# A change to a kernel

A Trainium2 kernel in Tile. Each change is traced through the code before it is run; then its result is given, and at the end why.

## The inputs

From the reference program:

~~~python
D_MODEL = 1024
BATCH = 1
SEQ = 256
DEPTH = 2
DEC_BATCH = 8
DEC_SEQ = 16
PAST_LEN = 256
CHUNK = 64
HEAD_DIM = 64
N_MIXERS = 2
A_HEADS = 16
A_LEFT_CHUNKS = 8
A_REL_CLIP = 128
B_Q_HEADS = 16
B_KV_HEADS = 4
B_WINDOW = 128
B_LEFT_CHUNKS = B_WINDOW // CHUNK
D_FF = 2816
ROPE_THETA = 10000.0
LN_EPS = 1e-5
DEEPNORM_ALPHA = (2.0 * DEPTH) ** 0.25
DEEPNORM_BETA = (8.0 * DEPTH) ** -0.25
N_A_LAYERS = (DEPTH + 1) // 2
N_B_LAYERS = DEPTH // 2
kernel_name = "streaming_chunkband_sinkswa_macaron_step"
_drawn_inputs = setup_inputs
def setup_inputs(seed: int = 0) -> dict:
    key = jax.random.key(seed)
    ks = jax.random.split(key, 16)
    f32 = jnp.float32
    def nrm(k, shape, scale):
        return scale * jax.random.normal(k, shape, f32)
    la = min(A_LEFT_CHUNKS * CHUNK, PAST_LEN)
    lb = min(B_WINDOW, PAST_LEN)
    qkv_b_cols = (B_Q_HEADS + 2 * B_KV_HEADS) * HEAD_DIM
    return {
        "x_prompt": nrm(ks[0], (BATCH, SEQ, D_MODEL), 1.0),
        "x_sample": nrm(ks[1], (DEC_BATCH, DEC_SEQ, D_MODEL), 1.0),
        "cache_a_k": nrm(ks[2], (N_A_LAYERS, DEC_BATCH, la, A_HEADS, HEAD_DIM), 1.0),
        "cache_a_v": nrm(ks[3], (N_A_LAYERS, DEC_BATCH, la, A_HEADS, HEAD_DIM), 1.0),
        "cache_b_k": nrm(ks[4], (N_B_LAYERS, DEC_BATCH, lb, B_KV_HEADS, HEAD_DIM), 1.0),
        "cache_b_v": nrm(ks[5], (N_B_LAYERS, DEC_BATCH, lb, B_KV_HEADS, HEAD_DIM), 1.0),
        "ln_g": 1.0 + nrm(ks[6], (DEPTH, 3, D_MODEL), 0.02),
        "ln_b": nrm(ks[7], (DEPTH, 3, D_MODEL), 0.02),
        "w_ffn_in": nrm(ks[8], (DEPTH, 2, D_MODEL, 2 * D_FF), D_MODEL ** -0.5),
        "w_ffn_down": nrm(ks[9], (DEPTH, 2, D_FF, D_MODEL), DEEPNORM_BETA * D_FF ** -0.5),
        "w_qkv_a": nrm(ks[10], (N_A_LAYERS, D_MODEL, 3 * A_HEADS * HEAD_DIM), D_MODEL ** -0.5),
        "w_o_a": nrm(ks[11], (N_A_LAYERS, A_HEADS * HEAD_DIM, D_MODEL),
                     DEEPNORM_BETA * (A_HEADS * HEAD_DIM) ** -0.5),
        "rel_bias_a": nrm(ks[12], (N_A_LAYERS, A_HEADS, 2 * A_REL_CLIP + 1), 0.5),
        "w_qkv_b": nrm(ks[13], (N_B_LAYERS, D_MODEL, qkv_b_cols), D_MODEL ** -0.5),
        "w_o_b": nrm(ks[14], (N_B_LAYERS, B_Q_HEADS * HEAD_DIM, D_MODEL),
                     DEEPNORM_BETA * (B_Q_HEADS * HEAD_DIM) ** -0.5),
        "sinks_b": nrm(ks[15], (N_B_LAYERS, B_Q_HEADS), 1.0),
    }
def setup_inputs(seed=0):
    import zlib
    import numpy as np
    out = dict(_drawn_inputs(seed))
    spreads = {}
    factors = {'sinks_b': 8.0}
    for name, (base, spread) in spreads.items():
        noise = np.random.default_rng([zlib.crc32(name.encode()), seed]).standard_normal(out[name].shape)
        drawn = base * np.exp(spread * noise) if base else spread * noise
        out[name] = __import__('jax').numpy.asarray(drawn.astype(out[name].dtype))
    for name, factor in factors.items():
        out[name] = (out[name] * factor).astype(out[name].dtype)
    return out
~~~

## The kernel

This version passes the check below. Parts that the changes do not touch are left out, as marked.

~~~python
import math
from contextlib import ExitStack
import numpy as np
import concourse.bass as bass
import concourse.tile as tile
from concourse import mybir
from concourse.masks import make_identity
from concourse._compat import with_exitstack
F32 = mybir.dt.float32
F32R = mybir.dt.float32r
AF = mybir.ActivationFunctionType
ALU = mybir.AluOpType
AX = mybir.AxisListType
PSUM = bass.MemoryType.PSUM
P = 128
D = 1024
KC = D // P
T = 384
NT = T // P
SEQ = 256
DB, DS = 8, 16
PAST = 256
HD = 64
# ... lines 24 to 30 stand in the diff
WINB = 128
ALPHA = 4.0 ** 0.25
EPS = 1e-5
SCALE = HD ** -0.5
NEG = -3.0e38
WARM = 2
@with_exitstack
def encoder_step(ctx, tc, a, o):
    nc = tc.nc
    const = ctx.enter_context(tc.tile_pool(name="const", bufs=1))
    xp = ctx.enter_context(tc.tile_pool(name="xp", bufs=1))
    gp = ctx.enter_context(tc.tile_pool(name="gp", bufs=1))
    stp = ctx.enter_context(tc.tile_pool(name="stp", bufs=4))
    wr = ctx.enter_context(tc.tile_pool(name="wr", bufs=3))
    ps = ctx.enter_context(tc.tile_pool(name="ps", bufs=8, space=PSUM))
    ident = const.tile([P, P], F32, name="ident")
    make_identity(nc, ident)
    mhalf = const.tile([P, 1], F32, name="mhalf")
    nc.gpsimd.memset(mhalf, -0.5)
# ... lines 50 to 70 stand in the diff
                    w = slice(c.start * P, c.stop * P)
                    nc.sync.dma_start(raw[:, w], a["w_first"][k, :, w])
                split(xTf[:, k].rearrange("p (t q) -> p t q", q=P), xh[:, :, k], xl[:, :, k])
# ... lines 74 to 104 stand in the diff
        nc.gpsimd.dma_start(gb[:, 1, :], a["ln_b"][layer, n].partition_broadcast(P))
        return gb
    def to_xT(t):
        for h in range(2):
            pt = bank()
            for j in range(4):
                nc.tensor.transpose(
                    out=pt[:, j * P:(j + 1) * P],
                    in_=x[:, t, (4 * h + j) * P:(4 * h + j + 1) * P],
                    identity=ident,
                )
            split(
                pt.rearrange("p (j q) -> p j q", q=P),
# ... lines 118 to 123 stand in the diff
        for h in range(2):
            sl = slice(h * 512, (h + 1) * 512)
            nc.vector.scalar_tensor_tensor(
                z[:, sl], z[:, sl], alpha, acc[h], op0=ALU.mult, op1=ALU.add
            )
            nc.vector.bn_stats(st[:, h, :], z[:, sl])
        mv = stp.tile([P, 2], F32, name="mv")
        nc.vector.bn_aggr(mv, st.rearrange("p a b -> p (a b)"))
        ve = stp.tile([P, 1], F32, name="ve")
        nc.vector.tensor_scalar(ve, mv[:, 1:2], eps, None, op0=ALU.add)
        rstd = stp.tile([P, 1], F32, name="rstd")
        nc.gpsimd.tensor_tensor(rstd, ve, mhalf, op=ALU.pow)
        for h in range(2):
            sl = slice(h * 512, (h + 1) * 512)
            nc.vector.scalar_tensor_tensor(
                z[:, sl], z[:, sl], mv[:, 0:1], gb[:, 0, sl], op0=ALU.subtract, op1=ALU.mult
            )
            if final and t < NT - 1 and h:
                nc.scalar.mul(z[:, sl], z[:, sl], rstd)
                nc.gpsimd.tensor_tensor(z[:, sl], z[:, sl], gb[:, 1, sl], op=ALU.add)
            else:
                nc.vector.scalar_tensor_tensor(
                    z[:, sl], z[:, sl], rstd, gb[:, 1, sl], op0=ALU.mult, op1=ALU.add
                )
            if final:
                nc.sync.dma_start(o["y"][t, :, sl], z[:, sl])
        if not final:
            pending.append(t)
    pending = []
# ... lines 153 to 172 stand in the diff
            def gated(hf, gate, up, name):
                sg = tp.tile(list(hf.shape), F32, name=name)
                nc.scalar.activation(sg, gate, AF.Silu)
                nc.vector.tensor_tensor(hf, sg, up, op=ALU.mult)
            def in_chunk(j):
# ... lines 178 to 200 stand in the diff
                    q = slice(t * P, (t + 1) * P)
                    pt = bank()
                    for j in range(2):
                        nc.tensor.transpose(out=pt[:, j * P:(j + 1) * P], in_=hf[:, j, :], identity=ident)
                    with tc.high_priority(offset=30):
                        for j in range(2):
                            split(pt[:, j * P:(j + 1) * P], hs[j][0][:, q], hs[j][1][:, q])
                last = None
                for t in range(NT):
                    flush(t)
                    pk = bank()
                    pv = pk.rearrange("p (s f) -> p s f", s=4)
# ... lines 213 to 223 stand in the diff
                    if last:
                        turn(*last)
                    last = t, hf
                for wn in ws:
                    W.done(wn)
                yield
                turn(*last)
# ... lines 231 to 250 stand in the diff
                    W.done(wn)
                for j in range(2):
                    hf = tp.tile([P, T], F32, name="hf")
                    gated(hf, pks[2 * j], pks[2 * j + 1], "sg")
                    hs[j] = hp.tile([P, T], F32R, name="hh"), hp.tile([P, T], F32R, name="hl")
                    split(hf, hs[j][0], hs[j][1])
            if first:
                opening()
                with tc.issue_after(hold(hs[1])):
# ... lines 260 to 281 stand in the diff
                    if h == 1:
                        flush(t - 1)
                    for j in range(NF - NTAIL, NF):
                        down(j, ws[j], t, h)
                        if t == NT - 1 and h == 1:
# ... lines 287 to 292 stand in the diff
        )
    class Flow:
        def __init__(self, room, width):
            self.room, self.width, self.clock = room, width, 0.0
            self.waiting, self.active, self.done = [], [], set()
        def add(self, needs, takes, unit):
            self.waiting.append((needs, takes, unit))
        def fits(self, takes):
            return all(
                sum(e[2].get(r, 0) for e in self.active) + n <= self.room[r] for r, n in takes.items()
            )
        def step(self, e):
            said = next(e[1], None)
            if said is None:
# ... lines 307 to 312 left out
        def pump(self):
            moved = False
            for e in list(self.active):
                if e[0] <= self.clock and e[4] <= self.done and self.fits(e[3]):
                    self.step(e)
                    moved = True
            for w in list(self.waiting):
                if len(self.active) >= self.width:
                    break
                if w[0] <= self.done and self.fits(w[1]):
                    self.waiting.remove(w)
                    e = [0.0, w[2], {}, {}, set()]
                    self.active.append(e)
                    self.step(e)
# ... lines 327 to 331 left out
        def until(self, *what):
            while not set(what) <= self.done:
                if not self.pump():
                    able = [
                        e for e in self.active
                        if e[4] <= self.done and self.fits({r: n for r, n in e[3].items() if r != "bank"})
# ... lines 338 to 340 left out
                    self.step(e)
    class Mixer:
        def __init__(self, kind, stack):
            self.kind = kind
            self.mp = stack.enter_context(tc.tile_pool(name=f"mp{kind}", bufs=1))
            self.m1 = stack.enter_context(tc.tile_pool(name=f"mo{kind}", bufs=1))
            self.m2 = stack.enter_context(tc.tile_pool(name=f"mq{kind}", bufs=2))
            self.m3 = stack.enter_context(tc.tile_pool(name=f"mr{kind}", bufs=3))
            self.m4 = stack.enter_context(tc.tile_pool(name=f"ms{kind}", bufs=4))
            self.oTp = self.mp.tile([P, KC, SEQ], F32, name=f"oTp{kind}")
            self.whole = set(range(KC))
            self.oTs = self.mp.tile([P, KC, P], F32, name=f"oTs{kind}")
            room = {"bank": 6, "kt": 2, "vc": 3, "s": 4, "bt": 4, "pT": 3, "ob": 2}
            if kind == "b":
                room = {"bank": 6, "sp": 3, "s": 3, "pTp": 2, "pT": 2, "qr": 2}
            self.flow = Flow(room, 6 if kind == "a" else 7)
            self.x_read = False
        def prompt_unit(self, c, qT, kT, v_of, heads, mask_of):
            masks = [mask_of(h) for h in heads]
            yield 0, 2.1, {"bt": 2}, {"bank": 2, "s": 2}
            pks = [bank(), bank()]
            for r in range(2):
                w = slice(64 * r, 64 * r + 64)
                nc.tensor.matmul(pks[r][:, 0:256], qT[w, 128:256], kT[w, 0:256], start=True, stop=True)
            for r in range(2):
                w = slice(64 * r, 64 * r + 64)
                nc.tensor.matmul(pks[r][:, 256:384], qT[w, 0:128], kT[w, 0:128], start=True, stop=True)
            ss = []
            for r in range(2):
                h = heads[r]
                s = self.m4.tile([P, T], F32, name="s")
                nm = stp.tile([P, 2], F32, name="nm")
                scores(s[:, 0:256], pks[r][:, 0:256], masks[r], nm[:, 0:1])
                scores(s[:, 256:384], pks[r][:, 256:384], masks[r][:, 128:256], nm[:, 1:2])
                sm = stp.tile([P, 2], F32, name="sm")
                for i, w in enumerate((slice(0, 256), slice(256, 384))):
# ... lines 377 to 381 left out
                for i, w in enumerate((slice(0, 256), slice(256, 384))):
                    nc.vector.tensor_scalar(s[:, w], s[:, w], rc[:, i:i + 1], None, op0=ALU.mult)
                ss.append(s)
            self.flow.done.add(("sc", c))
            yield 0.65, 2.45, {"bank": 2, "s": 2}, {"bank": 2, "pT": 2}
            pTs = []
            for r in range(2):
                pt = bank()
                for i, j in enumerate((2, 0, 1)):
                    nc.tensor.transpose(
                        out=pt[:, i * P:(i + 1) * P], in_=ss[r][:, j * P:(j + 1) * P], identity=ident
                    )
                pT = self.m3.tile([P, T], F32, name="pT")
                nc.scalar.copy(pT[:, :T], pt[:, :T])
                pTs.append(pT)
            yield 0.65, 0.455, {"bank": 2, "pT": 2}, {"bank": 1}
            po = bank()
            for r in range(2):
                w = slice(64 * r, 64 * r + 64)
                nc.tensor.matmul(po[w, 0:256], v_of(0, heads[r]), pTs[r][:, 0:256], start=True, stop=False)
            for r in range(2):
                w = slice(64 * r, 64 * r + 64)
# ... lines 404 to 407 left out
        def put_prompt(self, c, po):
            self.flow.clock += 0.65
            if self.x_read:
                self.split_prompt(c, po)
            else:
                nc.scalar.copy(self.oTp[:, c], po)
            self.flow.done.add(("p", c))
        def split_prompt(self, c, o):
            self.whole.discard(c)
            split(o.rearrange("p (t q) -> p t q", q=P), xh[:, 0:2, c], xl[:, 0:2, c])
# ... lines 418 to 427 stand in the diff
            for t, ks in [(t, ks) for ks in halves for t in range(2)] + [(2, ks) for ks in halves]:
                if t == 2:
                    self.flow.until(*samples[ks[0] // 4::2])
                    w = slice(ks[0], ks[0] + 4)
                    split(self.oTs[:, w], xh[:, 2, w], xl[:, 2, w])
                if ks[0] == 0:
                    accs[t] = [bank(), bank()]
                for k in ks:
                    if t == 0:
# ... lines 437 to 439 left out
                        ws[k] = W.take()
                    project(k, ws[k], t)
                    if t == 2:
                        W.done(ws[k])
                    self.flow.slot(1.3)
                if ks[0]:
                    with tc.high_priority(offset=5):
                        layer_norm(t, accs[t], ALPHA, EPS, gb, False)
                else:
# ... lines 449 to 462 stand in the diff
                for t in range(NT):
                    if first:
                        flush(t)
                    for i in range(KC // per):
                        if first and 2 * i == KC // per:
                            flush(t + 1)
                        products(i, t)
                        if whole and t == NT - 1:
                            W.done(ws[i])
                    each(t, acc[t])
                if not whole:
                    for wn in ws:
                        W.done(wn)
                return
            for i in range(KC // per):
                ws.append(W.take())
                for t in range(NT):
                    products(i, t)
                W.done(ws[i])
            for t in range(NT):
                each(t, acc[t])
    def mixer_a():
        with ExitStack() as st:
# ... lines 486 to 488 left out
            v = m.mp.tile([P, NT, D], F32, name="va")
# ... lines 490 to 494 left out
            def v_half(g):
                c = slice(512 * g, 512 * g + 512)
                def keep(t, acc):
                    nc.scalar.copy(v[:, t, c], acc)
                    nc.scalar.dma_start(o["av"][t, :, c], v[:, t, c])
                m.natural(512, keep, first=g == 0)
                flow.done.add(("v", g))
            def mask_of(h):
                bt = m.m4.tile([P, SEQ], F32, name="bt")
                nc.sync.dma_start(bt, a["bias_p"][h])
                return bt
            def qk(c):
                if c >= 2:
# ... lines 508 to 520 stand in the diff
                            flow.slot(1.95)
                    W.done(wn)
                    if s == 0:
                        qT = m.m2.tile([P, SEQ], F32, name="qTa")
                        nc.scalar.mul(qT, pk[:, 0:SEQ], SCALE)
                        pv = pk[:, SEQ:T].rearrange("p (b q) -> p b q", q=DS)
                        nc.scalar.mul(qbd[0:64, c, :, 0:DS], pv[0:64], SCALE)
                        nc.scalar.mul(qbd[64:P, c, :, DS:2 * DS], pv[64:P], SCALE)
                    else:
                        kT = m.m2.tile([P, T], F32, name="kTa")
                        nc.scalar.copy(kT, pk[:, :T])
                        nc.scalar.dma_start(o["akT"][c], kT)
                        nc.scalar.copy(kTs[:, c, :], pk[:, SEQ:T])
                        flow.done.add(("qk", c))
                        units[c] = qT, kT
            units = {}
            def prompt(c):
                qT, kT = units[c]
# ... lines 539 to 541 left out
            def sample(b, g):
# ... lines 543 to 552 left out
                pk = bank()
                for j in range(4):
                    nc.tensor.matmul(
                        pk[32 * j:32 * j + 32, 0:n], qbd[:, 4 * g + j, b, :], kt[:, j, :], start=True, stop=True
                    )
                s = m.m4.tile([P, T], F32, name="s")
                nm = stp.tile([P, 1], F32, name="nms")
                scores(s[:, :n], pk[:, :n], bs[:, g, :], nm)
# ... lines 561 to 565 left out
                pt = bank()
                for i in range(2):
                    nc.tensor.transpose(out=pt[:, i * P:(i + 1) * P], in_=s[:, i * P:(i + 1) * P], identity=ident)
                nc.tensor.transpose(out=pt[0:DS, PAST:PAST + P], in_=s[:, PAST:n], identity=ident)
                pT = m.m3.tile([P, T], F32, name="pT")
                nc.scalar.copy(pT[:, :PAST], pt[:, :PAST])
                nc.scalar.copy(pT[0:DS, PAST:PAST + P], pt[0:DS, PAST:PAST + P])
                yield 0.35, 1.78, {"vc": 1, "bank": 1, "pT": 1}, {"bank": 1, "ob": 1}
                po = bank()
                for i in range(3):
                    for j in range(4):
                        w = slice(i * P + 32 * j, i * P + 32 * j + 32)
                        d = slice(j * P, (j + 1) * P)
# ... lines 579 to 589 left out
                pv = pq[:, :P].rearrange("p (j r q) -> p j r q", j=4, r=2)
                w = slice(b * DS, b * DS + DS)
                for r in range(2):
                    e = slice(64 * r, 64 * r + 64)
                    nc.scalar.copy(m.oTs[e, 4 * g:4 * g + 4, w], pv[e, :, r, :])
                flow.done.add(("s", b, g))
            def add_p(c):
                flow.add({("qk", c), ("v", c // 4)}, {"bt": 2}, prompt(c))
            def add_s(b, g):
                flow.add({("qk", max(4 * g - 1, 0))}, {"kt": 1}, sample(b, g))
# ... lines 600 to 629 left out
    def mixer_b(sunk):
        with ExitStack() as st:
# ... lines 632 to 663 left out
            def keys(t, acc):
# ... lines 665 to 667 left out
                pt = bank()
# ... lines 669 to 684 left out
            def queries(t, c, acc):
# ... lines 686 to 690 left out
                pt = bank()[:, 0:HD * nh]
# ... lines 692 to 706 left out
            def prompt(c):
                g = c // 4
                pks = [bank(), bank()]
# ... lines 710 to 738 left out
                for h, js in enumerate(((0, 1, 2, 4), (3, 5))):
                    pt = bank()
                    for i, j in enumerate(js):
                        nc.tensor.transpose(
                            out=pt[:, i * P:(i + 1) * P], in_=sp[:, j * P:(j + 1) * P], identity=ident
                        )
                    nc.scalar.copy(
                        pT[:, 4 * h:4 * h + len(js)].rearrange("p j r q -> p (j r q)"), pt[:, 0:len(js) * P]
# ... lines 747 to 749 left out
                for t, js in enumerate((slice(0, 4), slice(4, 6))):
                    for r in range(2):
                        w = slice(64 * r, 64 * r + 64)
# ... lines 753 to 763 left out
            def sample(b, g):
                pk = bank()[:, 0:2 * n].rearrange("p (i k) -> p i k", i=2)
                for i in range(2):
                    for r in range(2):
                        w = slice(64 * r, 64 * r + 64)
                        nc.tensor.matmul(
                            pk[w, i, :], qs[w, g, b + i].rearrange("p j q -> p (j q)"), kc[w, b + i, g, :],
# ... lines 771 to 773 left out
                nc.vector.tensor_reduce(nm, pk, axis=AX.X, op=ALU.max, negate=True)
# ... lines 775 to 777 left out
                for i in range(2):
                    nc.scalar.activation(
                        s[:, i], pk[:, i], AF.Exp, bias=nm[:, i:i + 1], accum_out=sm[:, i:i + 1]
# ... lines 781 to 783 left out
                nc.vector.tensor_tensor(sm, sm, es, op=ALU.add)
                rc = stp.tile([P, 2], F32, name="rc")
                nc.vector.reciprocal(rc, sm)
                for i in range(2):
                    nc.vector.tensor_scalar(s[:, i], s[:, i], rc[:, i:i + 1], None, op0=ALU.mult)
                yield 0.5, 3.5, {"bank": 1, "s": 1}, {"bank": 1, "pT": 1}
                pt = bank()
                for i in range(2):
                    nc.tensor.transpose(out=pt[:, i * P:(i + 1) * P], in_=s[:, i, 0:P], identity=ident)
                for i in range(2):
                    nc.tensor.transpose(
                        out=pt[0:DS, (2 + i) * P:(3 + i) * P], in_=s[:, i, P:n], identity=ident
                    )
                pT = m.m2.tile([P, 512], F32, name="pT")
                nc.scalar.copy(pT[:, 0:2 * P], pt[:, 0:2 * P])
                nc.vector.tensor_copy(pT[0:DS, 2 * P:], pt[0:DS, 2 * P:])
                yield 0.45, 0.7, {"bank": 1, "pT": 1}, {"bank": 1}
                po = bank()[:, 0:P].rearrange("p (i m) -> p i m", i=2)
                for i in range(2):
                    for l in range(2):
                        for r in range(2):
                            w = slice(64 * r, 64 * r + 64)
                            u = slice((2 * l + i) * P + 64 * r, (2 * l + i) * P + 64 * r + 64)
                            d = slice(P * g + 64 * r, P * g + 64 * r + 64)
# ... lines 808 to 811 left out
                for i in range(2):
                    w = slice((b + i) * DS, (b + i) * DS + DS)
                    nc.scalar.copy(m.oTs[:, 4 * g:4 * g + 4, w], po[:, i, :].rearrange("p (j q) -> p j q", q=DS))
                flow.done.add(("s", b, g))
            def add_p(c):
                flow.add({("k", 0), ("k", 1), ("q", 0, c), ("q", 1, c)}, {"bank": 2, "sp": 1}, prompt(c))
            def add_s(b, g):
                flow.add({("k", 2)} | {("q", 2, 4 * g + j) for j in range(4)}, {"bank": 1, "s": 1}, sample(b, g))
            def take_q(t, acc):
                flow.add(set(), {"qr": 1}, queries(t, 0, acc))
            def take_kv(t, acc):
                flow.add(set(), {"qr": 1}, keys(t, acc[:, 0:KVB * HD]))
                nc.scalar.copy(v[:, t, :], acc[:, KVB * HD:])
                if t >= 1:
                    nc.scalar.dma_start(o["bv"][t - 1], v[:, t, :])
            def take_q2(t, acc):
                flow.waiting.insert(t, (set(), {"qr": 1}, queries(t, 4, acc)))
            m.natural(512, take_q, first=True)
# ... lines 830 to 839 left out
                add_s(b, 1)
            m.finish(gb, [("s", b, g) for b in range(0, DB, 2) for g in range(2)])
    order = ffn_order(0, 0)
    w = a["w_qk_a"]
    for g in range(2):
        order += [a["w_v_a"][g, i] for i in range(KC // 2)]
        order += [w[s, c] for c in range(4 * g, 4 * g + 4) for s in range(2)]
    order += [a["w_o_a"][k] for k in range(KC)]
    order += ffn_order(0, 1) + ffn_order(1, 0)
    order += [a["w_qkv_b"][c, i] for c in range(3) for i in range(KC // 2)]
# ... lines 850 to 865 stand in the diff
        mixer_a()
    ffn(0, 1, 2)
    ffn(1, 0, 0)
    mixer_b(sunk)
    ffn(1, 1, 2, final=True)
def _layout(i):
    c = np.ascontiguousarray
    f = {k: np.asarray(v) for k, v in i.items()}
    x = np.concatenate([f["x_prompt"].reshape(SEQ, D), f["x_sample"].reshape(DB * DS, D)])
    w_in = f["w_ffn_in"].reshape(2, 2, KC, P, 2, NF, P)
# ... lines 876 to 885 left out
    pair = np.array([8 * g + 4 * r + j for g in range(2) for j in range(4) for r in range(2)])
    wqb = np.concatenate([wqb[:, :D].reshape(D, HB, HD)[:, pair].reshape(D, D), wqb[:, D:]], axis=1)
    wqkv = np.concatenate([wqb[:, :512], wqb[:, D:], wqb[:, 512:D]], axis=1)
    wob = f["w_o_b"][0].reshape(HB, HD, D)[pair]
    half = HD // 2
    pos = np.concatenate([np.arange(SEQ), PAST + np.arange(DB * DS) % DS]).astype(np.float32)
    inv = np.float32(10000.0) ** (-np.arange(half, dtype=np.float32) / np.float32(half))
# ... lines 893 to 895 left out
    return {
        "x": c(x.reshape(NT, P, D)),
        "xT": c(x.T.reshape(KC, P, T).transpose(1, 0, 2)),
        "w_in": c(w_in.transpose(0, 1, 5, 4, 3, 2, 6).reshape(2, 2, NF, 2, P, KC * P)),
        "w_first": c(
            w_in[0, 0, :, :, :, 0:2].transpose(0, 1, 3, 2, 4).reshape(KC, P, 4 * P)
        ),
        "w_down": c(f["w_ffn_down"].reshape(2, 2, NF, P, D)),
# ... lines 904 to 917 left out
        "rope": c(rope.reshape(2, NT, P, HD).transpose(2, 0, 1, 3).astype(np.float32)),
    }
_OUTS = {
    "y": (NT, P, D),
    "akT": (8, P, T),
    "av": (NT, P, D),
# ... lines 924 to 926 left out
def kernel(**inputs):
# ... lines 928 to 930 left out
    data = _layout(inputs)
# ... lines 932 to 940 left out
    y = y.reshape(T, D)
    ak = akT.reshape(D, T).T
    av = av.reshape(T, D)
# ... lines 944 to 955 left out
~~~

## The check

Each version is built for the chip and then run in the instruction-level simulator with its race detector on. The run must end, and the outputs must be finite and agree with the reference within bounds. A version can fail by a data race, a semaphore race, a deadlock, NaN or inf, wrong values, a read of memory that it has not written, or a refusal by the build. The simulator fills memory that was never written with NaN and refuses most reads of bytes that still belong to an earlier tile. Tile gives a tile its slot at its first write; tiles of one tag take their slots in the order in which the code first writes them, while other ready work may be reordered; a deadlock over slots is found when the kernel is built.

## Change 1, to the kernel above

~~~diff
--- before.py
+++ after.py
@@ -24,7 +24,10 @@
 FF = 2816
 NF = FF // P
 NTAIL = 4
-RING = 8
+RING = 16
+UNIT = 512
+PLAIN = 4
+HQ = 64
 HA = 16
 HB, KVB = 16, 4
 CLIP = 128
@@ -50,21 +53,57 @@
     x = xp.tile([P, NT, D], F32, name="x")
     xh = xp.tile([P, NT, KC, P], F32R, name="xh")
     xl = xp.tile([P, NT, KC, P], F32R, name="xl")
-    ring_h = xp.tile([P, RING, 1024], F32R, name="ring_h")
-    ring_l = xp.tile([P, RING, 1024], F32R, name="ring_l")
+    ring_h = xp.tile([P, RING, UNIT], F32R, name="ring_h")
+    ring_l = xp.tile([P, RING, UNIT], F32R, name="ring_l")
     def bank():
         return ps.tile([P, 512], F32, name="bank")
     def split(src, hi, lo):
         nc.scalar.copy(hi, src)
         nc.vector.tensor_tensor(lo, src, hi.bitcast(F32), op=ALU.subtract)
+    class Chunk:
+        names = ("A11", "A12", "S2", "S1", "S3", "A22", "S4")
+        def __init__(self, ffn, gate, up):
+            self.ffn, self.src = ffn, (gate, up)
+        def make(self, name, hi, lo):
+            def add(out, p, q):
+                nc.vector.tensor_tensor(out, p, q, op=ALU.add)
+            if name == "A11":
+                raw = W.pairs.tile([P, 4, UNIT], F32, name="pair")
+                for s in range(2):
+                    nc.sync.dma_start(raw[:, 2 * s:2 * s + 2, :].rearrange("p a f -> p (a f)"), self.src[s])
+                self.a11, self.a12, self.a21, self.a22 = (raw[:, i, :] for i in range(4))
+                self.s1 = W.pairs.tile([P, UNIT], F32, name="s1")
+                split(self.a11, hi, lo)
+                add(self.s1, self.a21, self.a22)
+            elif name == "A12":
+                split(self.a12, hi, lo)
+                self.s3 = self.a21
+                add(self.s3, self.a11, self.a21)
+            elif name == "S2":
+                self.s2 = self.a11
+                add(self.s2, self.s1, self.a11)
+                split(self.s2, hi, lo)
+            elif name == "S1":
+                split(self.s1, hi, lo)
+            elif name == "S3":
+                split(self.s3, hi, lo)
+            elif name == "A22":
+                split(self.a22, hi, lo)
+            else:
+                add(self.a12, self.s2, self.a12)
+                split(self.a12, hi, lo)
     class Weights:
-        def __init__(self, order):
-            self.order, self.ready, self.used, self.free = order, 0, 0, [False] * len(order)
+        def __init__(self, jobs):
+            self.jobs, self.ready, self.used, self.units = jobs, 0, 0, 0
+            self.free, self.at, self.ffn, self.pairs = [], [], None, None
         def first(self):
             assert self.ready == 0
+            ring = [r[:, 0:8, :].rearrange("p (s a) f -> p s a f", a=2) for r in (ring_h, ring_l)]
             for k in range(KC):
-                raw = self.slabs[:, k]
-                f = slice(k * P, (k + 1) * P)
+                if k % 2 == 0:
+                    raws = wr.tile([P, 1024], F32, name="raw")
+                raw = raws[:, k % 2 * UNIT:(k % 2 + 1) * UNIT]
+                f = slice(k % 4 * P, (k % 4 + 1) * P)
                 nc.sync.dma_start(xTf[:, k, :], a["xT"][:, k, :])
                 cuts = (0, 1, 4) if k == 0 else (0, 4)
                 for c in map(slice, cuts[:-1], cuts[1:]):
@@ -74,31 +113,54 @@
                 for c in map(slice, cuts[:-1], cuts[1:]):
                     w = slice(c.start * P, c.stop * P)
                     split(
-                        raw[:, w].rearrange("p (s f) -> p s f", f=P), ring_h[:, c, f], ring_l[:, c, f]
-                    )
-            self.ready = 4
+                        raw[:, w].rearrange("p (s f) -> p s f", f=P), ring[0][:, c, k // 4, f], ring[1][:, c, k // 4, f]
+                    )
+            self.ready, self.units, self.at, self.free = 4, 8, [range(2 * i, 2 * i + 2) for i in range(4)], [False] * 8
         def ahead(self):
-            while self.ready < len(self.order) and (self.ready < RING or self.free[self.ready - RING]):
-                i = self.ready % RING
-                raw = wr.tile([P, 1024], F32, name="raw")
-                nc.sync.dma_start(raw, self.order[self.ready])
-                split(raw, ring_h[:, i, :], ring_l[:, i, :])
+            while self.ready < len(self.jobs):
+                job = self.jobs[self.ready]
+                chunk = isinstance(job, tuple)
+                if chunk and job[0].ffn != self.ffn:
+                    return
+                us = range(self.units, self.units + (job if isinstance(job, int) else 1 if chunk else 2))
+                if any(u >= RING and not self.free[u - RING] for u in us):
+                    return
+                self.at.append(us)
+                self.units = us.stop
+                self.free += [isinstance(job, int)] * len(us)
                 self.ready += 1
+                u = us.start % RING
+                if chunk:
+                    job[0].make(job[1], ring_h[:, u, :], ring_l[:, u, :])
+                elif not isinstance(job, int):
+                    raw = wr.tile([P, 1024], F32, name="raw")
+                    nc.sync.dma_start(raw, job)
+                    if u + 2 <= RING:
+                        split(raw.rearrange("p (a f) -> p a f", a=2), ring_h[:, u:u + 2, :], ring_l[:, u:u + 2, :])
+                    else:
+                        for h in range(2):
+                            split(raw[:, h * UNIT:(h + 1) * UNIT], *self.half(self.ready - 1, h))
         def take(self):
             self.ahead()
+            while isinstance(self.jobs[self.used], int):
+                self.used += 1
             n = self.used
             assert n < self.ready
             self.used += 1
             return n
-        def tile(self, n):
-            return ring_h[:, n % RING, :], ring_l[:, n % RING, :]
+        def half(self, n, h):
+            u = self.at[n][h] % RING
+            return ring_h[:, u, :], ring_l[:, u, :]
+        def slab(self, n, k):
+            return tuple(r[:, k % 4 * P:(k % 4 + 1) * P] for r in self.half(n, k // 4))
         def done(self, n):
-            self.free[n] = True
+            for u in self.at[n]:
+                self.free[u] = True
             self.ahead()
-    def mm3(out, lh, ll, rh, rl, first, last):
-        nc.tensor.matmul(out, lh, rh, start=first, stop=False)
-        nc.tensor.matmul(out, lh, rl, start=False, stop=False)
-        nc.tensor.matmul(out, ll, rh, start=False, stop=last)
+    def mm3(out, lh, ll, rh, rl, first, last, partial=False):
+        nc.tensor.matmul(out, lh, rh, start=first, stop=False, skip_group_check=partial)
+        nc.tensor.matmul(out, lh, rl, start=False, stop=False, skip_group_check=partial)
+        nc.tensor.matmul(out, ll, rh, start=False, stop=last, skip_group_check=partial)
     def load_gb(layer, n):
         gb = gp.tile([P, 2, D], F32, name="gb")
         nc.gpsimd.dma_start(gb[:, 0, :], a["ln_g"][layer, n].partition_broadcast(P))
@@ -118,6 +180,30 @@
                 xh[:, t, 4 * h:4 * h + 4, :],
                 xl[:, t, 4 * h:4 * h + 4, :],
             )
+            if comb:
+                if h == 0:
+                    xf = comb[0][2].tile([P, KC, P], F32, name="xf")
+                nc.scalar.copy(xf[:, 4 * h:4 * h + 4, :].rearrange("p k q -> p (k q)"), pt)
+        if comb:
+            combine(xf[:, 0:4, :], xf[:, 4:8, :], t)
+        else:
+            late.append(t)
+    comb, late = [], []
+    def combine_late():
+        while late:
+            t = late.pop(0)
+            xf = comb[0][2].tile([P, KC, P], F32, name="xf")
+            nc.gpsimd.tensor_tensor(xf, xh[:, t].bitcast(F32), xl[:, t].bitcast(F32), op=ALU.add)
+            combine(xf[:, 0:4, :], xf[:, 4:8, :], t)
+    def combine(b1, b2, t):
+        ch, cl, _ = comb[0]
+        b11, b12, b21, b22 = b1[:, :, 0:HQ], b1[:, :, HQ:P], b2[:, :, 0:HQ], b2[:, :, HQ:P]
+        nc.vector.tensor_tensor(b11, b11, b12, op=ALU.subtract)
+        nc.vector.tensor_tensor(b12, b22, b12, op=ALU.subtract)
+        nc.vector.scalar_tensor_tensor(b22, b11, -1.0, b22, op0=ALU.mult, op1=ALU.subtract)
+        nc.vector.scalar_tensor_tensor(b21, b22, -1.0, b21, op0=ALU.mult, op1=ALU.subtract)
+        for i, f in enumerate((b11, b22, b12, b21)):
+            split(f, ch[:, i, :, t, :], cl[:, i, :, t, :])
     def layer_norm(t, acc, alpha, eps, gb, final):
         z = x[:, t]
         st = stp.tile([P, 2, 6], F32, name="st")
@@ -153,20 +239,59 @@
     def flush(t):
         while pending and pending[0] <= t:
             to_xT(pending.pop(0))
+    STEPS = ("A11", "A12", None, "S2", "S1", None, "S3", None, None, "A22", "S4", None)
+    def ffn_plan(layer, which):
+        w_in = a["w_in"][layer, which]
+        downs = iter([(j, t, h) for j in range(NF - NTAIL) for t in range(NT) for h in range(2)])
+        n = (NF - NTAIL) * 2 * NT
+        steps, set_ = [], 0
+        for j in range(2, NF):
+            if j < PLAIN:
+                steps.append((j, None))
+                steps += [next(downs) for _ in range(2 * NT)]
+                set_ += 2 * NT
+                continue
+            chunk = Chunk((layer, which), w_in[j, 0], w_in[j, 1])
+            left = (n - 2 * NT * (PLAIN - 2)) * (j - PLAIN + 1) // (NF - PLAIN) + 2 * NT * (PLAIN - 2) - set_
+            set_ += left
+            for i, name in enumerate(STEPS):
+                if name:
+                    steps.append((j, (chunk, name)))
+                elif left:
+                    steps.append(next(downs))
+                    left -= 1
+            steps += [next(downs) for _ in range(left)]
+        assert next(downs, None) is None
+        return steps
     def ffn_order(layer, which):
         w_in, w_down = a["w_in"][layer, which], a["w_down"][layer, which]
-        order = []
-        for j in range(NF):
-            order += [w_in[j, 0], w_in[j, 1]]
-            if 2 <= j < NF - NTAIL + 2:
-                order.append(w_down[j - 2])
-        return order + [w_down[j] for j in range(NF - NTAIL, NF)]
+        order, seen = [w_in[j, s] for j in range(2) for s in range(2)], -1
+        for step in ffn_plan(layer, which):
+            if len(step) == 3:
+                if step[0] > seen:
+                    seen = step[0]
+                    order.append(w_down[seen])
+            elif step[1]:
+                order.append(step[1])
+            else:
+                order += [w_in[step[0], s] for s in range(2)]
+        order += [w_down[j] for j in range(NF - NTAIL, NF)]
+        n = sum(1 if isinstance(o, tuple) else 2 for o in order)
+        return order + ([-n % RING] if n % RING else [])
     gate = []
     def hold(h):
         seen = stp.tile([P, 1], F32, name="seen")
         return nc.gpsimd.tensor_copy(seen, h[1][:, 0:1].bitcast(F32)).ins
     def ffn(layer, which, n, first=False, final=False):
-        with tc.tile_pool(name="hp", bufs=NTAIL + 2) as hp, tc.tile_pool(name="tp", bufs=2) as tp:
+        with ExitStack() as pools:
+            hp = pools.enter_context(tc.tile_pool(name="hp", bufs=NTAIL + 2))
+            tp = pools.enter_context(tc.tile_pool(name="tp", bufs=2))
+            cp = pools.enter_context(tc.tile_pool(name="cp", bufs=1))
+            W.pairs = pools.enter_context(tc.tile_pool(name="pairs", bufs=2))
+            W.ffn = (layer, which)
+            comb[:] = [[cp.tile([P, 4, KC // 2, NT, HQ], F32R, name=n) for n in ("ch", "cl")] + [cp]]
+            if first:
+                start_up(tp)
             gb = None if first else load_gb(layer, n)
             hs = {}
             accs = [[None, None] for _ in range(NT)]
@@ -178,23 +303,78 @@
                 pp = []
                 for s in range(2):
                     wn = W.take()
-                    hi, lo = W.tile(wn)
-                    hi = hi.rearrange("p (k f) -> p k f", k=KC)
-                    lo = lo.rearrange("p (k f) -> p k f", k=KC)
                     pk = bank()[:, :T]
                     pv = pk.rearrange("p (t q) -> p t q", q=P)
                     for k in range(KC):
-                        mm3(pv, hi[:, k], lo[:, k], xh[:, :, k], xl[:, :, k], k == 0, k == KC - 1)
+                        mm3(pv, *W.slab(wn, k), xh[:, :, k], xl[:, :, k], k == 0, k == KC - 1)
                     pp.append(pk)
                     W.done(wn)
                 hf = tp.tile([P, T], F32, name="hf")
                 gated(hf, pp[0], pp[1], "sg")
                 hs[j] = hp.tile([P, T], F32R, name="hh"), hp.tile([P, T], F32R, name="hl")
                 split(hf, hs[j][0], hs[j][1])
+            def halves(b):
+                return b.rearrange("p (t a q) -> p a t q", a=2, q=HQ)
+            def chunk_step(j, name):
+                if name == "A11":
+                    hv["x"], hv["y"] = bank()[:, 0:T // 2], bank()[:, 0:T // 2]
+                    hv["hf"] = tp.tile([P, T], F32, name="hf")
+                    hv["sg"] = tp.tile([P, 2, T // 2], F32, name="sg")
+                    hv["up"] = tp.tile([P, T // 2], F32, name="up")
+                    hs[j] = hp.tile([P, T], F32R, name="hh"), hp.tile([P, T], F32R, name="hl")
+                X, Y, sg, up = hv["x"], hv["y"], hv["sg"], hv["up"]
+                hf = halves(hv["hf"])
+                out = Y if name in ("A11", "S2", "S3", "A22") else X
+                wn = W.take()
+                hi, lo = W.half(wn, 0)
+                for k in range(KC // 2):
+                    f = slice(k * P, (k + 1) * P)
+                    if name in ("S1", "S2", "S3", "A22"):
+                        i = ("S1", "S2", "S3", "A22").index(name)
+                        rh, rl = (c[:, i, k].rearrange("p t q -> p (t q)") for c in comb[0][:2])
+                        ov = out
+                    else:
+                        kk, q = (k, 0) if name == "A11" else (k + 4, 0) if name == "A12" else (k + 4, HQ)
+                        rh, rl = (c[:, :, kk, q:q + HQ] for c in (xh, xl))
+                        ov = out.rearrange("p (t q) -> p t q", q=HQ)
+                    mm3(
+                        ov, hi[:, f], lo[:, f], rh, rl, k == 0 and name in ("A11", "A12", "S1"),
+                        k == KC // 2 - 1, partial=True,
+                    )
+                W.done(wn)
+                def kept(name):
+                    b = tp.tile([P, T // 2], F32, name=name)
+                    nc.scalar.copy(b, Y)
+                    hv[name] = b
+                def gated_half(i, u):
+                    nc.vector.scalar_tensor_tensor(
+                        hf[:, i], u.rearrange("p (t q) -> p t q", q=HQ), -1.0,
+                        sg[:, i].rearrange("p (t q) -> p t q", q=HQ), op0=ALU.mult, op1=ALU.mult,
+                    )
+                def summed(out, kept):
+                    nc.vector.tensor_tensor(out, X, hv[kept], op=ALU.add)
+                if name == "A11":
+                    kept("p1")
+                elif name == "A12":
+                    summed(sg[:, 0], "p1")
+                    nc.scalar.activation(sg[:, 0], sg[:, 0], AF.Silu)
+                elif name == "S2":
+                    kept("u2")
+                elif name == "S3":
+                    kept("u3")
+                    summed(up, "u3")
+                elif name == "A22":
+                    gated_half(0, Y)
+                elif name == "S4":
+                    summed(sg[:, 1], "u2")
+                    nc.scalar.activation(sg[:, 1], sg[:, 1], AF.Silu)
+                    gated_half(1, up)
+                    split(hv["hf"], hs[j][0], hs[j][1])
+            hv = {}
             def first_chunks():
                 ws = [W.take() for _ in range(4)]
-                r = ws[0] % RING
-                assert r + 4 <= RING
+                r = W.at[ws[0]].start % RING
+                assert r + 8 <= RING
                 for j in range(2):
                     hs[j] = hp.tile([P, T], F32R, name="hh"), hp.tile([P, T], F32R, name="hl")
                 def turn(t, hf):
@@ -213,11 +393,12 @@
                     for k in range(KC):
                         if k == 4:
                             flush(t + 1)
-                        f = slice(k * P, (k + 1) * P)
-                        mm3(
-                            pv, xh[:, t, k], xl[:, t, k], ring_h[:, r:r + 4, f], ring_l[:, r:r + 4, f],
-                            k == 0, k == KC - 1,
+                        f = slice(k % 4 * P, (k % 4 + 1) * P)
+                        rh, rl = (
+                            b[:, r:r + 8, :].rearrange("p (s a) f -> p s a f", a=2)[:, :, k // 4, f]
+                            for b in (ring_h, ring_l)
                         )
+                        mm3(pv, xh[:, t, k], xl[:, t, k], rh, rl, k == 0, k == KC - 1)
                     pv = pk.rearrange("p (c s f) -> p c s f", c=2, s=2)
                     hf = tp.tile([P, 2, P], F32, name="hf2")
                     gated(hf, pv[:, :, 0, :], pv[:, :, 1, :], "sg2")
@@ -231,20 +412,17 @@
                 yield
             def down(j, wn, t, h):
                 hh, hl = hs[j]
-                hi, lo = W.tile(wn)
                 q = slice(t * P, (t + 1) * P)
-                c = slice(h * 512, (h + 1) * 512)
                 if accs[t][h] is None:
                     accs[t][h] = bank()
-                mm3(accs[t][h], hh[:, q], hl[:, q], hi[:, c], lo[:, c], j == 0, j == NF - 1)
+                mm3(accs[t][h], hh[:, q], hl[:, q], *W.half(wn, h), j == 0, j == NF - 1)
             def opening():
                 ws = [W.take() for _ in range(4)]
                 pks = [bank()[:, :T] for _ in ws]
                 for k in range(KC):
-                    f = slice(k * P, (k + 1) * P)
-                    for s, pk in enumerate(pks):
+                    for wn, pk in zip(ws, pks):
                         mm3(
-                            pk.rearrange("p (t q) -> p t q", q=P), ring_h[:, s, f], ring_l[:, s, f],
+                            pk.rearrange("p (t q) -> p t q", q=P), *W.slab(wn, k),
                             xh[:, :, k], xl[:, :, k], k == 0, k == KC - 1,
                         )
                 for wn in ws:
@@ -260,22 +438,35 @@
                     gb = load_gb(layer, n)
             else:
                 fc = first_chunks()
+                combine_late()
                 next(fc)
-            for j in range(2, NF):
-                in_chunk(j)
-                if first and j < 2 + NT:
+            wd = {}
+            for step in ffn_plan(layer, which):
+                if len(step) == 3:
+                    j, t, h = step
+                    if j not in wd:
+                        wd[j] = W.take()
+                    down(j, wd[j], t, h)
+                    if t == NT - 1 and h == 1:
+                        W.done(wd[j])
+                    continue
+                j, job = step
+                if job:
+                    chunk_step(j, job[1])
+                    if job[1] != "S4":
+                        continue
+                else:
+                    in_chunk(j)
+                if first and j == 2:
+                    for t in range(NT):
+                        combine(*(xTf[:, i:i + 4, t * P:(t + 1) * P] for i in (0, 4)), t)
+                if first and PLAIN <= j < PLAIN + NT:
                     with tc.issue_after(hold(hs[j])):
-                        nc.gpsimd.dma_start(x[:, j - 2, :], a["x"][j - 2])
+                        nc.gpsimd.dma_start(x[:, j - PLAIN, :], a["x"][j - PLAIN])
                 if first and j == 8:
                     gate.append(hold(hs[j]))
                 if j == 2 and not first:
                     next(fc)
-                if j < NF - NTAIL + 2:
-                    wn = W.take()
-                    for t in range(NT):
-                        for h in range(2):
-                            down(j - 2, wn, t, h)
-                    W.done(wn)
             ws = {j: W.take() for j in range(NF - NTAIL, NF)}
             for t in range(NT):
                 for h in range(2):
@@ -287,6 +478,9 @@
                             W.done(ws[j])
                 with tc.high_priority(offset=20):
                     layer_norm(t, accs[t], 2.0 * ALPHA, 4.0 * EPS, gb, final)
+            comb.clear()
+            late.clear()
+            W.ffn = None
     def scores(out, products, bias, least):
         nc.vector.tensor_tensor_reduce(
             out, products, bias, scale=-1.0, scalar=-NEG, op0=ALU.add, op1=ALU.min, accum_out=least
@@ -418,10 +612,8 @@
         def finish(self, gb, samples):
             accs = {}
             def project(k, wn, t):
-                hi, lo = W.tile(wn)
                 for h in range(2):
-                    c = slice(h * 512, (h + 1) * 512)
-                    mm3(accs[t][h], xh[:, t, k], xl[:, t, k], hi[:, c], lo[:, c], k == 0, k == KC - 1)
+                    mm3(accs[t][h], xh[:, t, k], xl[:, t, k], *W.half(wn, h), k == 0, k == KC - 1)
             ws = [None] * KC
             self.x_read = True
             halves = (range(0, KC // 2), range(KC // 2, KC))
@@ -449,14 +641,14 @@
                     flush(t - 2)
         def natural(self, n, each, first=False, whole=False):
             per = 1024 // n
+            assert per == 2
             ws, acc = [], [None] * NT
             def products(i, t):
                 if i == 0:
                     acc[t] = bank()[:, 0:n]
-                hi, lo = W.tile(ws[i])
                 for j in range(per):
-                    k, c = per * i + j, slice(j * n, (j + 1) * n)
-                    mm3(acc[t], xh[:, t, k], xl[:, t, k], hi[:, c], lo[:, c], k == 0, k == KC - 1)
+                    k = per * i + j
+                    mm3(acc[t], xh[:, t, k], xl[:, t, k], *W.half(ws[i], j), k == 0, k == KC - 1)
                 self.flow.slot(1.3)
             if first or whole:
                 ws = [W.take() for _ in range(KC // per)]
@@ -508,13 +700,10 @@
                     flow.until(("sc", c - 2))
                 for s in range(2):
                     wn = W.take()
-                    hi, lo = W.tile(wn)
-                    hi = hi.rearrange("p (k f) -> p k f", k=KC)
-                    lo = lo.rearrange("p (k f) -> p k f", k=KC)
                     pk = bank()
                     for k in range(KC):
                         mm3(
-                            pk[:, :T].rearrange("p (t q) -> p t q", q=P), hi[:, k], lo[:, k], xh[:, :, k], xl[:, :, k],
+                            pk[:, :T].rearrange("p (t q) -> p t q", q=P), *W.slab(wn, k), xh[:, :, k], xl[:, :, k],
                             k == 0, k == KC - 1,
                         )
                         if k % 4 == 3:
@@ -850,16 +1039,14 @@
     order += [a["w_o_b"][k] for k in range(KC)]
     order += ffn_order(1, 1)
     W = Weights(order)
-    with tc.tile_pool(name="ini", bufs=1) as ini:
-        xTf = ini.tile([P, KC, T], F32, name="xTf")
-        W.slabs = ini.tile([P, KC, 4 * P], F32, name="slabs")
-        warm = ini.tile([P, 512], F32, name="warm")
+    xTf = x.rearrange("p t d -> p (t d)").rearrange("p (k n) -> p k n", k=KC)
+    def start_up(pool):
+        warm = pool.tile([P, 512], F32, name="warm")
         nc.vector.memset(warm, 0.0)
         idle = bank()
         for _ in range(WARM):
             nc.tensor.matmul(idle, warm[:, 0:P], warm, start=True, stop=True)
         W.first()
-        W.ahead()
     ffn(0, 0, 0, first=True)
     with tc.issue_after(gate[0]):
         sunk = load_sinks()
~~~

### Trace

1. Hunks in order.
- Constants: `RING` 16, `UNIT` 512, `PLAIN` 4, `HQ` 64. The rings keep 32 KiB each.
- `Chunk.make`: tags `pair` [P,4,512] and `s1` in pool `pairs`; in-place sums.
- `Weights`: units, padding jobs, `half`, `slab`; `first` stages through `wr`.
- `mm3` gains `skip_group_check`.
- `to_xT`, `combine_late`, `combine`: tag `xf`, outputs `ch`, `cl`.
- `ffn_plan`, `ffn_order`: new job order.
- `ffn`: pools `cp`, `pairs`; `start_up(tp)`.
- `chunk_step`: banks X, Y; tags `hf`, `sg`, `up`, `p1`, `u2`, `u3`.
- `first_chunks`, `down`, `opening`, `finish`, `natural`, `qk`: new accessors.
- Main loop follows the plan; the `x` loads move to j = 4, 5, 6.
- `ini` is removed; `xTf` becomes a view of `x`.

2. SBUF per partition during the first `ffn`, in bytes. `x` 12288, `xh` and `xl` 24576, rings 65536, `gb` 8192, `wr` 12288, `ident` 512: 123392. `hp`: 2 tags × 6 × 1536 = 18432. `cp`: `ch` and `cl` are 4·4·3·64·4 = 12288 each, `xf` 4096: 28672. `pairs`: 2 × (8192 + 2048) = 20480. `tp` × 2: `warm` 2048, `hf` 1536, `sg` 1536, `up`, `p1`, `u2`, `u3` 768 each: 8192 × 2 = 16384. Total 207360. Later calls swap `warm` for `hf2` and `sg2`, 1024 each, giving the same total. The Trainium skill's page "SBUF — State Buffer" gives about 208 KiB usable. That leaves about 5,500 for `mhalf`, the `stp` tags (four small slots each) and `load_sinks`, whose lines are left out. The printed tiles fit.

3. Ring layout. `first` writes slab s, chunk k to unit 2s + k//4, columns (k%4)·128. `slab(n,k)` reads `half(n, k//4)` at the same columns, with `at[i] = range(2i, 2i+2)`. `ahead` splits a [P,1024] weight into units u and u+1, so k 0..3 land in u and k 4..7 in u+1. `first_chunks` needs `r + 8 <= RING`. Units per `ffn`: 8 + 8 (j = 2, 3) + 18·7 + 22·2 = 186, padded by 6 to 192 = 12·16. Mixer A takes (8 + 16 + 8)·2 = 64 units, mixer B (12 + 8)·2 = 40. Starts: 0, 256, 448, 680; 680 % 16 = 8, and 8 + 8 ≤ 16 holds. Pads are marked free and skipped by `take`. A wrap at u = 15 goes through `half` per unit.

4. Does `take` ever find `n >= ready`? Plan: n = 18·6 = 108 downs, 12 after j = 2, 3, then 96 over 18 chunks, 5 or 6 each. For j = 4, `left` = 96//18 = 5: four in the `None` slots, one after. Cumulative after j = 21 is 108, so the assert holds. A `w_down` is held across six downs, about 8 chunk units plus the next 2, under 16. The tail holds 4 weights, 8 units. Chunk jobs stop `ahead` only while `W.ffn` differs, and the first chunk job sits 10 jobs into its `ffn`. Order and plan come from one function, so the takes match.

5. Does a down read `hs[j]` before it exists, or exhaust `hp`? After chunk j the last down index is about (12 + 5.33(j−3))/6 − 1: 1.8 at j = 4, 17 at j = 21. It is always below j. Live `hs` while chunk 21 is written: the downs 102..107 of j = 17 (cumulative after j = 20 is 12 + 90 = 102), so 17..21, five tiles. At chunk 20, cumulative before is 12 + 85 = 97, so 16..20. Slots are 6; this closes.

6. PSUM banks: six `accs` open through `down(0)`, first called after chunk 2, plus X and Y: 8. For `not first`, `next(fc)` at j = 2 runs `turn` after `in_chunk(2)` and before any down. X and Y are released after S4's `summed` and A22's `gated_half`, which need no further bank.

7. Flags. The Trainium skill's page "PSUM — Partial Sum Buffer" states that `first_mm` clears the bank's bits, and that a synchronised read of a partial sum is allowed. Y starts at A11 and accumulates S2, S3, A22. X starts at A12, restarts at S1 after `summed` has read it, and accumulates S4. X and Y are separate banks, so no start clears the other group.

8. Algebra. The raw units are a11 = gate k0-3, a12 = gate k4-7, a21 = up k0-3, a22 = up k4-7. `combine`, with original values: c0 = b11−b12; c2 = b22−b12; c1 = −c0−b22 = b12−b11−b22; c3 = −c1−b21 = b11−b12+b22−b21. Weights: s1 = a21+a22, s3 = a11+a21, s2 = s1+a11, s4 = s2+a12. `f` order (b11, b22, b12, b21) gives c0, c1, c2, c3, used by S1, S2, S3, A22.
- p1 = a11·b11; `sg[:,0]` = a12·b21 + p1, the gate of half 0.
- u2 = p1 + s2·c1; u3 = u2 + s3·c2.
- Coefficients in u3: a11: b11 + c1 + c2 = 0. a21: c1 + c2 = −b11. a22: c1.
- Y after A22: a22 gets c1 + c3 = −b21. Y = −(a21·b11 + a22·b21), and the −1.0 in `gated_half` restores up of half 0.
- `up` = s1·c0 + u3: a21: −b12; a22: c0 + c1 = −b22. This is minus up of half 1.
- `sg[:,1]` = s1·c0 + s4·b22 + u2: a11: b11 + c1 + b22 = b12; a12: b22; a21 and a22: c0 + c1 + b22 = 0. This is the gate of half 1.
All four products come out right.

9. In-place order in `make`. `s1` is formed before `a21` becomes s3. s3 reads `a11` before S2 overwrites it. `a22` is never altered, and S4 reads `s2` intact. Tile tracks these on one tile. The `pair` slot is freed by S4's split two chunks back, whose ring unit is earlier in the order.

10. Who writes `ch` and `cl` before chunk 4? First call: `combine` on `xTf` at j = 2, in place, after the splits in `first` have read it. The `x` loads come later and are WAR on tile `x`; `x` is first read as tokens in `layer_norm`. Call (0,1): `finish` flushes tile 0 with `comb` empty, so it enters `late`; `late` was cleared after the first call and the t = 2 split into `xh` precedes. Tiles flushed for mixer A at its start also enter `late`: 0, 1, 2. `combine_late` then combines [0,1,2,0]: entries 1 and 2 use `xh` holding attention outputs, which `finish` wrote. `flush` in `first_chunks` later rewrites those slices of `ch` with right values before chunk 4. With `xf` at one slot, each tile is written and read in turn. Call (1,0): `late` is empty, and all three pending tiles flush with `comb` set. The comprehension's `n` does not leak into `load_gb`.

11. Operands. `combine_late` on GpSimd touches SBUF only. `summed` and `gated_half` take at most one PSUM input. `ch`, `cl` and the rings are written by `split` as float32r. `hf[:, i]` is [P,3,64], matching `u`. Tag `sg` sizes agree at 1536 bytes.

12. Weighing. No printed line yields a certain fault. SBUF is tight with about 5,500 bytes for unseen tiles, so a build refusal is the main possible failure. The riskiest access is the partial read of Y between matmuls, closed by separate banks and `skip_group_check=partial`. The forecast is a pass.

Verdict before the run: it passes the check (chance of passing: 66 in 100).

### Result

The version read memory that it had not written, or went out of bounds.

~~~text
RuntimeError: Attempt to read data for sbuf tensor ch_8820 (id: 828) accessed memory that's potentially conflicting with
  - ch_5556 (line 292, id: 579)
~~~

## Trying a fix

The message says that a read through `ch_8820` met bytes that still belong to `ch_5556`. Line 292, the `comb[:] = [[cp.tile(...)...]]` line, is printed for the earlier tile. Call (1,0) directly follows call (0,1), most likely this pair. The tail of (0,1) calls `flush(t - 1)` at t = 1 and t = 2, so tokens 0 and 1 leave `pending` while `comb` still names the old tiles. `to_xT` combines them there and adds nothing to `late`. Call (1,0) makes new tiles, finds `late` empty and flushes only token 2. S2 at j = 4 reads all three tokens. The change's `comb.clear()` comes only after the tail; step 10 wrongly counts three pending tiles. Tail flushes must enter `late`, and the next call must combine them. Clearing `comb` before the tail covers every call.

~~~diff
--- before.py
+++ after.py
@@ -468,4 +468,5 @@
                 if j == 2 and not first:
                     next(fc)
+            comb.clear()
             ws = {j: W.take() for j in range(NF - NTAIL, NF)}
             for t in range(NT):
@@ -479,6 +480,4 @@
                 with tc.high_priority(offset=20):
                     layer_norm(t, accs[t], 2.0 * ALPHA, 4.0 * EPS, gb, final)
-            comb.clear()
-            late.clear()
             W.ffn = None
     def scores(out, products, bias, least):
~~~

At (1,0) `late` is [0, 1], and `xh` and `xl` still hold those tokens; token 2 flushes into the new tiles before j = 4. No chunk step follows the new clear. Calls after a mixer get [0, 1, 2, 0]: the entries for 1 and 2 combine finite attention outputs, which later flushes overwrite. Tile orders the single `xf` slot, and no space is added. The remaining risk is a second fault in the later calls, which the stopped run had not reached. Chance of passing: 77 in 100.

The patched version passed the check.

The pass confirms the cause: with tail flushes entered in `late`, every slice is written before it is read; the patched version was not run on a chip. For this fault the old `comb.clear()` matters only by its place: `comb` still names the old tiles during the tail, and call (1,0) replaces them with or without that line. This is a cure. It gives up the direct PSUM copy for tail tokens, rebuilt as `xh` plus `xl`. After a mixer, entries 1 and 2 are combined from values that later flushes replace, and token 0 is combined twice.

## Why change 1 failed

The check's rule decides: the simulator refuses most reads of bytes that still belong to an earlier tile, this one among them. In the original kernel the tail's flush wrote only `xh` and `xl`, which outlive the call, so flushing early was harmless.

Harm on a chip is unsettled (not run): the old `ch` and `cl` hold the right values for tokens 0 and 1, which helps only if each new tile stands at the address of the old one.

The trace in hindsight. Step 10 went wrong: "Call (1,0): `late` is empty, and all three pending tiles flush with `comb` set." It assumed that `pending` holds [0, 1, 2] when an `ffn` ends. No step visited the tail's `if h == 1: flush(t - 1)`, which the kernel's listing prints a few lines above the place where the diff adds `comb.clear()` and `late.clear()`. Running it for t = 1 and 2 leaves `pending` = [2].

The same miss spoils the account of call (0,1): in the failing version the start of mixer A flushes only tile 2, so `late` is [2, 0], not [0,1,2,0]. The longer list arises only in the patched version. All three slices are still written there.

Step 4 miscounts the slots: `STEPS` has five `None` entries, so all five downs of j = 4 stand in them and none comes after; its conclusion holds. Step 5's 1.8 at j = 4 is an estimate; the exact index is 2 (downs 12..16), still below j. Step 12's "No printed line yields a certain fault" falls with step 10. The sums of steps 2 and 3 recount correctly. The space risk of step 12 did not occur: the failing version was built before its run stopped, and the patched version, which needs no `xf` in the first call and the same tags in the later ones, was built too.

To carry over. When a change adds a per-call buffer that is filled as a side effect of a deferred queue such as `pending`, run that queue by hand across every boundary between calls, tail flushes included. Name for each slice that the call reads the write into the new tile, not into its predecessor.
